# A change to a kernel

A Trainium2 kernel in raw Bass. Each change is traced through the code before it is run; then its result is given, and at the end why.

## The inputs

From the reference program:

~~~python
D_MODEL = 1024
BATCH = 1
SEQ = 256
DEPTH = 2
HEAD_DIM = 64
Q_BLOCK = 128
NSA_HEADS = 8
NSA_KV_HEADS = 2
CMP_LEN = 32
CMP_STRIDE = 16
CMP_HIDDEN = 256
SLC_LEN = 64
SLC_TOPN = 16
NSA_WINDOW = 512
FORCE_SCORE = 1e4
SB_HEADS = 4
SWA_HEADS = 4
SWA_KV_HEADS = 2
SWA_WINDOW = 128
NUM_BUCKETS = 32
MAX_DISTANCE = 128
N_BIAS_HEADS = NSA_HEADS + SWA_HEADS
D_FF = 2816
NORM_EPS = 1e-6
NEG_INF = -1e30
N_BRANCHES = 3
SPLIT_SIZES = (
    NSA_HEADS * HEAD_DIM,
    NSA_KV_HEADS * HEAD_DIM, NSA_KV_HEADS * HEAD_DIM,
    NSA_KV_HEADS * HEAD_DIM, NSA_KV_HEADS * HEAD_DIM,
    NSA_KV_HEADS * HEAD_DIM, NSA_KV_HEADS * HEAD_DIM,
    3 * NSA_HEADS,
    SB_HEADS * HEAD_DIM, SB_HEADS * HEAD_DIM, SB_HEADS * HEAD_DIM,
    SWA_HEADS * HEAD_DIM, SWA_KV_HEADS * HEAD_DIM, SWA_KV_HEADS * HEAD_DIM,
    N_BRANCHES * D_MODEL,
)
D_IN = sum(SPLIT_SIZES)
SPLIT_POINTS = tuple(int(p) for p in np.cumsum(SPLIT_SIZES)[:-1])
CHUNK = 64
N_MEM = 256
D_MIX = D_MODEL
def setup_inputs(seed=0):
    out = dict(first_inputs(seed))
    for name, value in second_inputs(seed + 1).items():
        if name != "x":
            out[name + "_2"] = value
    return out
def setup_inputs(seed=0):
    import zlib
    import numpy as np
    out = dict(_drawn_inputs(seed))
    spreads = {}
    factors = {'nsa_q_norm': 5.378,
     'nsa_k_norm': 4.363,
     'swa_q_norm': 8.0,
     'swa_k_norm': 3.403,
     'swa_sinks': 3.377,
     'gla_norm_g_2': 8.0,
     'b_s_2': 3.865,
     'sgu_ln_g_2': 5.336,
     'sgu_ln_b_2': 6.545,
     'b_router_2': 3.273}
    for name, (base, spread) in spreads.items():
        noise = np.random.default_rng([zlib.crc32(name.encode()), seed]).standard_normal(out[name].shape)
        drawn = base * np.exp(spread * noise) if base else spread * noise
        out[name] = __import__('jax').numpy.asarray(drawn.astype(out[name].dtype))
    for name, factor in factors.items():
        out[name] = (out[name] * factor).astype(out[name].dtype)
    return out
~~~

## The kernel

This version passes the check below. Parts that the changes do not touch are left out, as marked.

~~~python
import math
from contextlib import ExitStack, contextmanager
import numpy as np
import concourse.bass as bass
from concourse import mybir
F32 = mybir.dt.float32
F32R = mybir.dt.float32r
ALU = mybir.AluOpType
ACT = mybir.ActivationFunctionType
AX = mybir.AxisListType
P = 128
S = 256
T = S // P
D = 1024
K = D // P
# ... lines 16 to 19 left out
HD = 64
D_IN = 5656
W1 = [256] * 9 + [24] + [256] * 13
N1 = len(W1)
OFF1 = [sum(W1[:j]) for j in range(N1)]
D_IN2 = 2576
N2 = 11
SLOTS = 4
ESLOTS = 6
SLOT = 2048
NE = 16
DE = 512
NG_ = 4
EG = NE // NG_
SEATS = 64
NCMP = 15
(SQ_, SK_, NQ, KS, KW, VS, VW, WQ, WK, KC, WV, VC, NG, SV_, BG) = (
    0, 256, 512, 1024, 1152, 1280, 1408, 1536, 1792, 1920, 2048, 2176, 2304, 2328, 2584)
GQ, GK, GV, GR, GA, SU, SV2 = 0, 256, 512, 1024, 1536, 1552, 2064
COLS2 = [(GA, 16), (GK, 256), (GQ, 256), (SV2, 256), (SV2 + 256, 256), (GV, 256), (GV + 256, 256),
         (GR, 256), (GR + 256, 256), (SU, 256), (SU + 256, 256)]
NUNIT = N2 + 8
WIDTH2 = [K * n for _, n in COLS2] + [SLOT] * 8
AHEAD = (11, 12, 13, 14)
ROW_A, ROW_D = 11 + len(AHEAD), 8
def taken_at(l, i):
    if i in AHEAD and l:
        return "a", 12 + AHEAD.index(i)
    own = N2 + 4 if l == 0 else N2
    if i < own or i == 15:
        return ("d", l * ROW_D + (min(i, own) + 1) // 2) if i % 2 else ("a", l * ROW_A + i // 2 + 1)
    return "a", l * ROW_A + (own + 1) // 2 + 1 + ((16, 17, 18) if l == 0 else (18, 16, 17)).index(i)
ALPHA = (2.0 * L) ** 0.25
V_F1, V_MIX, V_F2, V_POS, V_QN, V_KN, V_WQN, V_WKN, V_GN, V_BS = 0, 8, 16, 24, 40, 41, 42, 43, 44, 48
VL = 52
(O_ID, O_MB, O_MS, O_MC, O_MCN, O_SB, O_SBN, O_U, O_ONE, O_REV, O_CHO, O_NTH, O_FOLD) = (
    0, 128, 384, 640, 670, 700, 1084, 1468, 1596, 1724, 1852, 1854, 1982)
CONW = 1998
NLOAD = 5
COPIES = 16
UNITS = [(0, 0, 0, 4), (1, 0, 0, 4), (0, 1, 0, 2), (1, 1, 0, 2), (0, 1, 2, 2), (1, 1, 2, 2), (2, 0, 0, 2), (2, 1, 0, 2)]
NU = len(UNITS)
T_Q, T_KS, T_KW, T_WQ, T_WK, T_SQ, T_SK = 0, 4, 5, 6, 8, 9, 11
class Count:
    def __init__(self):
        self.v, self.n = 0, 0
    def mark(self):
        return self.v, self.n
    def back(self, m):
        self.v, self.n = m
    def turn(self, m, i, per):
        self.v = m[0] + i * per
    def after(self, m, count, per):
        self.v, self.n = m[0], m[1] + count * per
class Splits(Count):
    def __init__(self):
        super().__init__()
        self.first, self.last = None, 1
    def enter(self):
        self.first, self.start = self.n, 1 - self.last
    def leave(self):
        self.last = self.start if (self.n - 1 - self.first) % 3 == 0 else 1 - self.start
        self.first = None
    def buffer(self, pair, third):
        if self.first is None:
            self.last = 1 - self.last
            return pair[:, self.last, :]
        i = (self.n - 1 - self.first) % 3
        return third if i == 2 else pair[:, self.start if i == 0 else 1 - self.start, :]
class Ring(Count):
    def __init__(self):
        super().__init__()
        self.f, self.loads, self.slot, self.experts = 0, [0] * ESLOTS, 0, None
    def next(self):
        i = 0 if self.experts is None else (self.n - self.experts) % ESLOTS
        if self.experts is None:
            self.slot = self.n % SLOTS
        else:
            self.slot = (self.experts + i) % SLOTS if i < SLOTS else i
        self.n += 1
        self.loads[self.slot] += 1
        return self.slot
    def skip(self, count):
# ... lines 103 to 109 stand in the diff
        later = self.experts is not None and self.n - self.experts > SLOTS
        return self.v + self.n - (ESLOTS - SLOTS if later else 0)
    def mark(self):
        return self.v, self.n, self.f, list(self.loads)
# ... lines 114 to 120 stand in the diff
class Steps(Count):
    def __init__(self, eng, sem):
        super().__init__()
        self.eng, self.sem = eng, sem
    def put(self, ins):
        ins.then_inc(self.sem, 1)
        self.n += 1
    def settle(self):
        self.eng.wait_ge(self.sem, self.v + self.n)
    def link(self, ins):
        self.put(ins)
        self.settle()
def wait_apart(eng, sem, value, held, least):
    if not isinstance(value, int):
        value = eng.compute_val(value)
    eng.wait_ge(held, least)
    eng.wait_ge(sem, value)
@contextmanager
def loop(eng, count, *counters):
    before = [c.mark() for c, _ in counters]
    with eng.Fori(0, count) as i:
        for (c, per), m in zip(counters, before):
            c.turn(m, i, per)
        yield i
        for (c, per), m in zip(counters, before):
            assert c.n - m[1] == per, f"a turn has {c.n - m[1]} steps, not {per}"
    for (c, per), m in zip(counters, before):
        c.after(m, count, per)
def build(nc, a, out, con, hot_rev, vect, scratch):
    ctx = ExitStack()
    with ctx:
        def sb(name, shape, dtype=F32):
            return ctx.enter_context(nc.sbuf_tensor(name, shape, dtype))[:]
        def over(name, shape, at, dtype=F32R):
            return nc.alloc_sbuf_tensor_at(name, shape, dtype, offset=at).ap()
        def sem(name):
            return ctx.enter_context(nc.semaphore(name))
        CON = sb("CON", [P, CONW])
        IDENT = CON[:, O_ID:O_ID + P]
        X = sb("X", [P, T, D])
        at_tmp = nc.sbuf_base
        TMP = sb("TMP", [P, T, D])
        HTS = sb("HTS", [P, 2, K, S], F32R)
        HTH, HTL = HTS[:, 0], HTS[:, 1]
        at_ring = nc.sbuf_base
        sb("RING4", [P, SLOTS, SLOT])
        at_proj = nc.sbuf_base
        assert at_proj == at_ring + 4 * SLOTS * SLOT
        PROJ = sb("PROJ", [P, T, D_IN])
        at_tt = nc.sbuf_base
        TT = sb("TT", [P, 20, S])
        at_kd = nc.sbuf_base
        KD = sb("KD", [P, 2560])
        at_zs = nc.sbuf_base
        ZS = sb("ZS", [P, 4, 384])
        BIAS = sb("BIAS", [P, 12, S])
        BIASC = sb("BIASC", [P, 16, NCMP])
        RH = sb("RH", [P, 2, SLOT], F32R)
        at_pr = nc.sbuf_base
        PR = sb("PR", [P, 2, 4, S])
        at_pt = nc.sbuf_base
        PT = sb("PT", [P, 2, 2, 512])
        at_y = nc.sbuf_base
        Y = sb("Y", [P, T, D])
        LV = sb("LV", [P, VL + 2])
        VECT = sb("VECT", [P, L * VL])
        HS = sb("HS", [64, 2, 256])
        HST = sb("HST", [P, 2, 64])
        HSTV = sb("HSTV", [P, 2, 4, 32])
        KCN = sb("KCN", [64, 2, HD])
        KCT = sb("KCT", [P, 64])
        VCB = sb("VCB", [P, 4, HD])
        at_pc = nc.sbuf_base
        PC = sb("PC", [P, 16, 32])
        SMALL = sb("SMALL", [P, 512])
        SINK = sb("SINK", [P, L, 4])
        NEGH = sb("NEGH", [P, 64])
        EPS = sb("EPS", [P, 2])
        WAB = sb("WAB", [17, S])
        AT = sb("AT", [32, S])
# ... lines 201 to 221 left out
        RINGS = over("RINGS", [P, ESLOTS, SLOT], at_ring, F32)
        RL = over("RL", [P, ESLOTS, SLOT], at_ring)
# ... lines 224 to 263 left out
        def main_rows(e):
            return slice(64 * (e % 2), 64 * (e % 2) + 64)
# ... lines 266 to 279 left out
        ring_full = [sem(f"ring_full{i}") for i in range(ESLOTS)]
# ... lines 281 to 368 left out
        gl_cum = sem("gl_cum")
        gl_exp = sem("gl_exp")
        kdec_ready = sem("kdec_ready")
        kv_ready = sem("kv_ready")
        state_ready = sem("state_ready")
        go_ready = sem("go_ready")
        go_sq = sem("go_sq")
        unit_a = sem("unit_a")
        unit_d = sem("unit_d")
        go_taken = sem("go_taken")
        few_ms = sem("few_ms")
        few_rstd = sem("few_rstd")
        gelu_ready = sem("gelu_ready")
        sv_centred = sem("sv_centred")
        sv_sq = sem("sv_sq")
        vn_ready = sem("vn_ready")
        mix_ready = sem("mix_ready")
        layer_in = sem("layer_in")
        ws_copied = sem("ws_copied")
        lngb_in = sem("lngb_in")
        qk_a = sem("qk_a")
        qk_d = sem("qk_d")
        xs_ready = sem("xs_ready")
        xm_ready = sem("xm_ready")
        xe_ready = sem("xe_ready")
        xp_ready = sem("xp_ready")
        xt_ready = sem("xt_ready")
        xt_a = sem("xt_a")
        xo_ready = sem("xo_ready")
        xo_h = sem("xo_h")
        xo_l = sem("xo_l")
        rt_in = sem("rt_in")
        rt_exp = sem("rt_exp")
        rt_cols = sem("rt_cols")
        rt_ready = sem("rt_ready")
        oh_ready = sem("oh_ready")
        pos_ready = sem("pos_ready")
        crowd_known = sem("crowd_known")
        seat_ready = sem("seat_ready")
        seat_tr = sem("seat_tr")
        seat_taken = sem("seat_taken")
        xh_ready = sem("xh_ready")
        xl_ready = sem("xl_ready")
        gather_ready = sem("gather_ready")
        seat_a = sem("seat_a")
        scatter_ready = sem("scatter_ready")
        rests_copied = sem("rests_copied")
        fold_ready = sem("fold_ready")
        gate_silu = sem("gate_silu")
        hid_rows = sem("hid_rows")
        hid_tr = sem("hid_tr")
        eh_h = sem("eh_h")
        eh_l = sem("eh_l")
        y_half = sem("y_half")
        y_h = sem("y_h")
        y_l = sem("y_l")
        out_stored = sem("out_stored")
        act_step = sem("act_step")
        dve_step = sem("dve_step")
        pool_step = sem("pool_step")
        def tr1(l, k):
            return l * 5 + k
        def tr2(l, k):
            return 5 * L + l * 4 + k + (1 if l + k else 0)
        MEM_TR = 5 * L + 1
        def version(block, l, k):
            return 3 * L * block + 3 * l + k
        def rows_src(block, l):
            return l if block == 0 else L + l
        x_view = a["x"][0].rearrange("(t p) n -> p t n", p=P)
        out_view = out[0].rearrange("(t p) n -> p t n", p=P)
        block = ctx.enter_context(nc.Block())
        @block.sync
        def _(sp):
            ring = Ring()
            sp.dma_start(IDENT, con[:, O_ID:O_ID + P]).then_inc(ident_loaded, 16)
            sp.dma_start(VECT, vect).then_inc(vect_loaded, 16)
            def load(src, shape_fn):
                slot = ring.next()
                sp.wait_ge(chunks_done, ring.free())
# ... lines 449 to 459 stand in the diff
            def rows(w, l, r0, n=D):
                src = w[l, bass.ds(r0, 2 * P), :].rearrange("(k p) n -> p k n", p=P)
                load(src, lambda r: r[:, 0:2 * n].rearrange("p (k n) -> p k n", n=n))
            def many(count, fn):
                for j in range(count):
                    fn(j)
            def swiglu(l, n):
                def pair(j):
                    cols(a[n + "_w_gate"], l, j * 256, 256)
                    cols(a[n + "_w_up"], l, j * 256, 256)
                many(FP, pair)
                many(FR, lambda j: rows(a[n + "_w_down"], l, j * 256))
            for l in range(L):
                swiglu(l, "ffn1")
                for j in range(N1):
                    cols(a["w_in"], l, OFF1[j], W1[j])
                    if j in (12, 13):
                        for i in range(2):
                            src = a[f"nsa_cmp_{'kv'[j - 12]}_w1"][l, i * 1024:(i + 1) * 1024, :].rearrange("(k p) n -> p k n", p=P)
                            load(src, lambda r: r.rearrange("p (k n) -> p k n", n=256))
                    if j == 15:
                        for kv in ("k", "v"):
                            src = a[f"nsa_cmp_{kv}_w2"][l].rearrange("(k p) n -> p k n", p=P)
                            load(src, lambda r: r[:, 0:2 * HD].rearrange("p (k n) -> p k n", n=HD))
                rows(a["w_up_nsa"], l, 0)
                rows(a["w_up_nsa"], l, 256)
                rows(a["w_up_sb"], l, 0)
                rows(a["w_up_swa"], l, 0)
                many(4, lambda j: rows(a["w_out"], l, j * 256))
                swiglu(l, "ffn2")
            for l in range(L):
                for j in range(9):
                    cols(a["w_in_2"], l, *COLS2[j])
                load(a["w_s_2"][l].rearrange("g t s -> t g s"),
                     lambda r: r[:, 0:512].rearrange("p (g s) -> p g s", s=P))
                for j in range(9, N2):
                    cols(a["w_in_2"], l, *COLS2[j])
                if l == 0:
                    many(4, lambda j: cols(a["wk_x_2"], l, j * 256, 256))
                for j in (0, 1) if l == 0 else (0, 3, 1):
                    cols(a["wv_x_2"], l, j * 256, 256)
                many(4, lambda j: rows(a["w_out_2"], l, j * 256))
                for j in (2, 3) if l == 0 else (2,):
                    cols(a["wv_x_2"], l, j * 256, 256)
                many(4, lambda j: cols(a["wq_x_2"], l, j * 256, 256))
                many(4, lambda j: rows(a["wo_x_2"], l, j * 256))
                if l == 0:
                    cols(a["wk_x_2"], 1, 0, 256)
                src_r = a["w_router_2"].rearrange("(i p k) n -> p i (k n)", p=P, k=4)
                load(src_r, lambda r: r[:, 0:K * NE].rearrange("p (i n) -> p i n", i=2))
                if l == 0:
                    cols(a["wk_x_2"], 1, 256, 256)
                    cols(a["wk_x_2"], 1, 512, 256)
                def downs(e):
                    for j in range(2):
                        load(a["w_down_2"][l, e, j * 256:(j + 1) * 256, :].rearrange("(p k) n -> p (k n)", p=P), lambda r: r)
                ring.experts = ring.n
                for e in range(NE):
                    for n in ("w_gate_2", "w_up_2"):
                        for i in range(2):
                            load(a[n][l, e, i * 512:(i + 1) * 512, :].rearrange("(p k) n -> p (k n)", p=P), lambda r: r)
                    if e:
                        downs(e - 1)
                downs(NE - 1)
                ring.experts = None
                if l == 0:
                    cols(a["wk_x_2"], 1, 768, 256)
        @block.gpsimd
        def _(pool):
            steps = Steps(pool, pool_step)
            nc.gpsimd.memset(NEGH, -0.5).then_inc(zeroed, 1)
            nc.gpsimd.memset(EPS, 1e-5).then_inc(zeroed, 1)
            nc.gpsimd.dma_start(RB, a["rel_bias"]).then_inc(consts_loaded, 16)
            nc.gpsimd.dma_start(HOTR, hot_rev).then_inc(consts_loaded, 16)
            pool.wait_ge(ring_full[0], 16)
            nc.gpsimd.dma_start(CON[:, P:CONW], con[:, P:CONW]).then_inc(consts_loaded, 16)
            nc.gpsimd.dma_start(SINK.rearrange("p l h -> p (l h)"),
                                a["swa_sinks"].rearrange("l h -> (l h)").rearrange("(o n) -> o n", o=1).to_broadcast([P, L * 4])).then_inc(consts_loaded, 16)
            nc.gpsimd.dma_start(BR, a["b_router_2"].rearrange("(o n) -> o n", o=1).to_broadcast([P, NE])).then_inc(consts_loaded, 16)
            nc.gpsimd.memset(PC, 0.0).then_inc(zeroed, 1)
            nc.gpsimd.memset(AT, 1.0).then_inc(zeroed, 1)
            nc.gpsimd.memset(VCB, 0.0).then_inc(zeroed, 1)
            pool.wait_ge(zeroed, 2)
            def mix_rstd(n):
                pool.wait_ge(squares_ready, n + 1)
                steps.link(nc.gpsimd.tensor_scalar(SMALL[:, 2:4], SMALL[:, 0:2], 1.0 / D, 1e-6, ALU.mult, ALU.add))
                nc.gpsimd.tensor_tensor(SMALL[:, 4:6], SMALL[:, 2:4], NEGH[:, 0:2], ALU.pow).then_inc(rstd_ready, 1)
            for l in range(L):
                mix_rstd(version(0, l, 0))
                if l == 0:
                    pool.wait_ge(bias_row, 1)
                    nc.gpsimd.dma_start(scratch.rearrange("r h n -> h r n"), spread(VBIAS, 1, COPIES)).then_inc(bias_stored, 16)
                    pool.wait_ge(bias_stored, 16)
                    for q in range(0, P, COPIES):
                        pool.wait_ge(chunks_done, SLOTS + 7 + q // COPIES)
                        nc.gpsimd.dma_start(BIAS[q:q + COPIES, :, :], bass.AP(tensor=scratch.tensor, offset=S - 1 - q,
                                                                              ap=[[12 * 512 - 1, COPIES], [512, 12], [1, S]])).then_inc(bias_loaded, 16)
                mix_rstd(version(0, l, 1))
                nc.gpsimd.memset(BTF.rearrange("p (m g n) -> p m g n", g=2, n=32)[:, :, :, NCMP:32], 0.0).then_inc(pads_zeroed, 1)
                for at, n in ((48, 24), (72, 12)):
                    pool.wait_ge(head_ms, 2 * l + at // 72 + 1)
                    nc.gpsimd.tensor_tensor(SMALL[:, at + 48:at + 48 + n], SMALL[:, at:at + n], NEGH[:, 0:n], ALU.pow).then_inc(head_rstd, 1)
                pool.wait_ge(few_ms, l + 1)
                nc.gpsimd.tensor_tensor(SMALL[0:64, 141:142], SMALL[0:64, 140:141], NEGH[0:64, 0:1], ALU.pow).then_inc(few_rstd, 1)
                mix_rstd(version(0, l, 2))
            for l in range(L):
                for k in range(3):
                    pool.wait_ge(x_rows, 2 * version(1, l, k) + 2)
                    if k == 0:
                        nc.gpsimd.dma_start(WAB[0:16, :], a["w_a2_2"][l]).then_inc(layer_in, 16)
                        nc.gpsimd.dma_start(WAB[16:17, :], a["b_a_2"][bass.ds(l, 1), :]).then_inc(layer_in, 16)
                        nc.gpsimd.dma_start(SGB[:, 0, :], a["sgu_ln_g_2"][bass.ds(l, 1), :].to_broadcast([P, 512])).then_inc(layer_in, 16)
                        nc.gpsimd.dma_start(SGB[:, 1, :], a["sgu_ln_b_2"][bass.ds(l, 1), :].to_broadcast([P, 512])).then_inc(layer_in, 16)
                    for i, n in enumerate(("ln_g_2", "ln_b_2")):
                        nc.gpsimd.dma_start(LNGB[:, i, :], a[n][bass.ds(l, 1), k, :].to_broadcast([P, D])).then_inc(lngb_in, 16)
                    if k == 0:
                        pool.wait_ge(few_ms, L + 2 * l + 1)
                        nc.gpsimd.tensor_tensor(SMALL[:, 184:192], SMALL[:, 168:176], NEGH[:, 0:8], ALU.pow).then_inc(few_rstd, 1)
                        pool.wait_ge(few_ms, L + 2 * l + 2)
                        nc.gpsimd.tensor_tensor(SMALL[:, 176:184], SMALL[:, 160:168], NEGH[:, 0:8], ALU.pow).then_inc(few_rstd, 1)
        @block.tensor
        def _(pe):
            ring = Ring()
            mm = nc.tensor.matmul
            splits = Splits()
            def take():
                slot = ring.next()
                pe.wait_ge(ring_full[slot], ring.full())
                return RINGS[:, slot, :]
            def split_products(width, early, items, ht=None, half=None, between=None, gate=None, rounded_first=True, per_bank=2):
                slot = ring.next()
                splits.n += 1
                pe.wait_ge(wh_ready, splits.v + splits.n)
                listed = items(splits.buffer(RH, RH3)[:, 0:width], RL[:, slot, 0:width])
                def rounded(dst, a_, b_, start, stop, left):
                    mm(dst, a_[0], b_[0], start=start, stop=False)
                    mm(dst, a_[0], b_[1], start=False, stop=False) if left else mm(dst, a_[1], b_[0], start=False, stop=False)
                def rest(dst, a_, b_, start, stop, left):
                    return mm(dst, a_[1], b_[0], start=False, stop=stop) if left else mm(dst, a_[0], b_[1], start=False, stop=stop)
                def rows_rest(dst, a_, b_, start, stop, left):
                    return mm(dst, a_[0], b_[1], start=False, stop=stop) if left else mm(dst, a_[1], b_[0], start=False, stop=stop)
                def weights_rest(dst, a_, b_, start, stop, left):
                    return mm(dst, a_[1], b_[0], start=False, stop=stop) if left else mm(dst, a_[0], b_[1], start=False, stop=stop)
                def rows_rounded_first(items, n, per):
                    if per == 2:
                        pe.wait_ge(wl_ready, splits.v + splits.n)
                    for i, item in enumerate(items):
                        if i % per == 0:
                            pe.wait_ge(ht_h, n * 4 + i // per + 1)
                        dst, a_, b_, start, stop, left = item
                        mm(dst, a_[0], b_[0], start=start, stop=False)
                        if per == 2:
                            weights_rest(dst, a_, b_, start, False, left)
                    for i, item in enumerate(items):
                        if i % per == 0:
                            ht_wait(n, i // per)
                        dst, a_, b_, start, stop, left = item
                        made = rows_rest(dst, a_, b_, start, stop and per == 2, left)
                    if per > 2:
# ... lines 619 to 634 left out
                if half is not None:
                    last.then_inc(half, 1)
# ... lines 637 to 648 left out
            def to_column_parts(bank, n=None, rounded_first=True):
                slot = ring.next()
# ... lines 651 to 656 left out
                wh, wl = (w.rearrange("p (k n) -> p k n", n=256) for w in (splits.buffer(RH, RH3), RL[:, slot, :]))
# ... lines 658 to 709 left out
            def add_rows(bank, lhs, k0, first, end, tiles=T, half=None, gate=None, ht=None):
                order = [(k, t) for t in range(tiles) for k in range(2)] if half is not None else [(k, t) for k in range(2) for t in range(tiles)]
# ... lines 712 to 716 left out
                split_products(SLOT, 4 if half is not None else 4 * tiles, items, ht, half=half, gate=gate, per_bank=8)
            def transpose_rows(src, n, bank=0):
                for b in range(4):
                    for k in range(2):
                        for t in range(T):
                            last = nc.tensor.transpose(PS[:, bank + b, k * S + t * P:k * S + (t + 1) * P],
                                                       src[:, t, (2 * b + k) * P:(2 * b + k + 1) * P], IDENT)
                    last.then_inc(tr_ready, 1)
            def in_order(k):
                return slice(k * P, (k + 1) * P)
            def fourth(k):
                return slice(k // 4 * 512 + k % 4, (k // 4 + 1) * 512, 4)
            def by_two(k):
                return slice(k // 2 * S + k % 2, (k // 2 + 1) * S, 2)
            def transpose_halves(src, n, rows, first, left=None, tail=1, upper=None, bank=0, block=in_order):
                pe.wait_ge(ht_l, n * 4 + 4)
                pe.wait_ge(rows, first)
                for b in range(4):
                    if b == 2 and upper is not None:
                        pe.wait_ge(unit_a, upper)
                    for k in range(2):
                        nc.tensor.transpose(PS[:, bank + b, k * S:k * S + P], src[:, 0, block(2 * b + k)], IDENT)
# ... lines 739 to 742 left out
                for b in range(4):
                    if b == 2 and left is not None:
                        pe.wait_ge(rows, first + tail)
                    for k in range(2):
                        last = nc.tensor.transpose(PS[:, bank + b, k * S + P:(k + 1) * S], src[:, 1, block(2 * b + k)], IDENT)
# ... lines 748 to 756 left out
            def swiglu(l, f):
# ... lines 758 to 781 left out
                for j in range(FR):
                    pe.wait_ge(hidden_ready, done + j + 3)
                    add_rows(low, GT, 2 * j, j == 0, j == FR - 1, half=rows_half if j == FR - 1 else None)
            def rows_product(lhs, nchunk, bank, k0=0, ht=None, half=None, gate=None):
                for j in range(nchunk):
                    if ht is not None and j:
                        ht_wait(ht, k0 // 2 + j)
                    add_rows(bank, lhs, k0 + 2 * j, j == 0, j == nchunk - 1, half=half if j == nchunk - 1 else None, gate=None if j else gate, ht=None if j else ht)
            pe.sem_inc(chunks_done, SLOTS)
            pe.wait_ge(ident_loaded, 16)
            for l in range(L):
# ... lines 793 to 996 left out
                rows_product(YT, 1, 0, k0=4, half=up_half)
                pe.wait_ge(rows_taken, l + 1)
                rows_product(YT, 1, 4, k0=6, half=up_half)
                n = tr1(l, 3)
                transpose_halves(Y, n, merged_rows, 3 * l + 1, (merged_rows, 3 * l + 2), 2)
                rows_product(HT, 4, 4, ht=n, half=rows_half)
                swiglu(l, 1)
            def layer(l):
# ... lines 1005 to 1022 left out
                for i in range(15 if l == 0 else N2):
# ... lines 1024 to 1049 left out
                    if i == 7:
# ... lines 1051 to 1054 left out
                        for c in range(4):
                            t, half = c // 2, 64 * (c % 2)
                            for h in range(4):
                                o, at = 64 * (h % 2), (c // 2) * S + (h // 2) * P
                                last = mm(PS[o:o + 64, 2 + c % 2, at:at + P], KDEC[half:half + 64, t, h * HD:(h + 1) * HD],
                                          PROJ2[half:half + 64, t, GV + h * P:GV + (h + 1) * P], start=True, stop=True)
                        last.then_inc(kv_ready, 1)
                    if i == 8:
                        pe.wait_ge(state_ready, l * 4 + 4)
                        for c in range(4):
                            t, half = c // 2, 64 * (c % 2)
                            for h in range(4):
                                o = 64 * (h % 2)
                                last = mm(PS[half:half + 64, 4 + 2 * (h % 2) + t, (h // 2) * P:(h // 2 + 1) * P], TT[o:o + 64, h // 2, c * 64:(c + 1) * 64],
# ... lines 1069 to 1096 left out
                rows_product(HT, 4, 4, half=rows_half, gate=lambda: taken(16))
# ... lines 1098 to 1130 left out
                def projected(j):
# ... lines 1132 to 1134 left out
                    add_rows(4, HT, 2 * j, j == 0, j == 3, half=rows_half if j == 3 else None)
# ... lines 1136 to 1167 left out
                slot = ring.next()
# ... lines 1169 to 1203 left out
                def stacked(bank, i, j):
                    slot = ring.next()
                    splits.n += 1
                    pe.wait_ge(wh_ready, splits.v + splits.n)
                    wh, wl = (w.rearrange("p (k n) -> p k n", n=DE) for w in (splits.buffer(RH, RH3), RL[:, slot, :]))
# ... lines 1209 to 1222 left out
                def down_last(e):
# ... lines 1224 to 1230 left out
                    split_products(SLOT, 2, items, half=y_half)
# ... lines 1232 to 1240 left out
                def gather(g, half):
                    for k in range(4 * half, 4 * half + 4):
                        if half:
                            pe.wait_ge(seat_a, 8 * (l * NG_ + g) + k - 3)
                        at = slice(k * P, (k + 1) * P)
# ... lines 1246 to 1376 left out
        def _(act):
# ... lines 1378 to 1405 left out
            def split_first():
                slot = ahead.next()
                splits.n += 1
                half = SLOT // 2
                act.wait_ge(ring_full[slot], ahead.full())
                act.wait_ge(first_rounded, 1)
                A(splits.buffer(RH, RH3)[:, half:SLOT], RINGS[:, slot, half:SLOT], ACT.Copy).then_inc(wh_ready, 1)
            def split(width=SLOT, back=2):
                slot = ahead.next()
                splits.n += 1
                act.wait_ge(ring_full[slot], ahead.full())
                act.wait_ge(chunks_done, ahead.v + SLOTS + ahead.n - back)
                A(splits.buffer(RH, RH3)[:, 0:width], RINGS[:, slot, 0:width], ACT.Copy).then_inc(wh_ready, 1)
            def split_router():
                slot = ahead.next()
                splits.n += 1
                act.wait_ge(ring_full[slot], ahead.full())
                act.wait_ge(chunks_done, ahead.v + SLOTS + ahead.n - 2)
                pair = splits.buffer(RH, RH3)[:, 0:2 * NE * K].rearrange("p (k n) -> p k n", n=2 * NE)
                A(pair[:, :, 0:NE], RINGS[:, slot, 0:NE * K].rearrange("p (k n) -> p k n", n=NE), ACT.Copy).then_inc(wh_ready, 1)
# ... lines 1426 to 1602 left out
            for l in range(L):
# ... lines 1604 to 1655 left out
                    chunk()
                    take_unit(18)
                    split()
                ht_copy(tr2(l, 1), HT, V_GN, 4)
                chunk()
                take_unit(16)
                split()
                for j in range(3):
                    chunk()
                    split()
                deviations(l, 0)
                chunk()
                split()
                chunk()
                take_unit(17)
                if l == 0:
                    split()
                ht_copy(tr2(l, 2), HT)
                if l:
                    split()
                if l == 0:
                    chunk()
                    take_unit(18)
                    split()
                def take_query(j):
                    A(TT[:, 2 * j:2 * j + 2, :], PS[:, 0 if j else 7, :].rearrange("p (k n) -> p k n", k=2), ACT.Copy).then_inc(qk_a, 1)
                def head_exp(h):
                    act.wait_ge(xm_ready, l * 4 + h + 1)
                    for t in range(T):
                        last = A(PR[:, t, h, :], PS[:, 2 + h % 2, t * S:(t + 1) * S], ACT.Exp, scale=1.0 / 16,
                                 bias=SMALL[:, 208 + 2 * h + t:209 + 2 * h + t], accum_out=SMALL[:, 216 + 2 * h + t:217 + 2 * h + t])
                    last.then_inc(xe_ready, 1)
                def take_weights(h, bank):
                    act.wait_ge(xt_ready, l * 4 + h + 1)
                    A(PXT[:, :, h, :], PS[:, bank, :].rearrange("p (b n) -> p b n", b=2), ACT.Copy).then_inc(xt_a, 1)
                def round_output(h, bank):
                    act.wait_ge(xo_ready, l * 4 + h + 1)
                    A(HTH[:, 2 * h:2 * h + 2, :], PS[:, bank, :].rearrange("p (k n) -> p k n", k=2), ACT.Copy).then_inc(xo_h, 1)
                chunk()
                take_query(0)
                split()
                chunk()
                split()
                head_exp(0)
                chunk()
                take_query(2)
                split()
                head_exp(1)
                take_weights(0, 4)
                chunk()
                split()
                head_exp(2)
                take_weights(1, 5)
                round_output(0, 6)
                take_weights(2, 4)
                head_exp(3)
                round_output(1, 0)
                chunk()
                split()
                take_weights(3, 1)
                round_output(2, 2)
                chunk()
                split()
                round_output(3, 3)
                chunk()
                splits.enter()
                if l == 0:
                    split()
                    ring.n += 1
                    deviations(l, 1)
                    split_router()
                    split(back=3)
                    chunk()
                    take_ahead(11, 2)
                else:
                    split_router()
                    ring.n += 1
                    deviations(l, 1)
                    ahead.experts = ahead.n
                    split()
# ... lines 1736 to 1749 stand in the diff
                    split(back=3)
                    chunk()
                    take_ahead(12, 5)
                split(back=3)
                def hidden_rounded(e, tiles):
                    act.wait_ge(hid_tr, l * NE + e + 1)
                    A(EH[0][:, :, 0:tiles * P], PS[:, 2:2 + tiles, :].rearrange("p b n -> p (b n)").rearrange("p (k n) -> p k n", k=4), ACT.Copy).then_inc(eh_h, 1)
                def expert(e, tiles, left=True, more=True):
                    chunk()
                    if left:
                        hidden_rounded(e - 1, tiles)
                    split(back=3)
                    chunk()
                    if left:
                        act.wait_ge(hid_rows, l * NE + e)
                    A(ESIL[:, 0:tiles, :], PS[:, 0:tiles, :], ACT.Silu).then_inc(gate_silu, 1)
                    split(back=3)
                    if left:
                        chunk()
                        split(back=3)
                        chunk()
                        split(back=3)
                    chunk()
                    split(back=3)
                    chunk()
                    if more:
                        split(back=3)
                wait_apart(act, crowd_known, l + 1, consts_loaded, 16 * NLOAD)
                crowded = act.value_load(CROWDED[0:1, 0:1], min_val=0, max_val=1)
                before = [c.mark() for c in (ring, ahead, splits)]
                with act.If(crowded < 1):
                    def gathered(g, half):
                        for k in range(4 * half, 4 * half + 4):
                            act.wait_ge(gather_ready, 8 * (l * NG_ + g) + k + 1)
                            A(XS[:, k].rearrange("p j n -> p (j n)"), PS[:, GBANK[k % 4], :], ACT.Copy).then_inc(seat_a, 1)
                    def seats(g):
                        act.wait_ge(seat_tr, l * NG_ + g + 1)
                        for e in range(2):
                            A(SEL[main_rows(e), g % 2, :, e, :], PS[main_rows(e), 1, 0:2 * P].rearrange("p (q n) -> p q n", q=2), ACT.Copy)
                        A(SEATT[:, g].rearrange("p t n -> p (t n)"), PS[:, 1, 2 * P:4 * P], ACT.Copy).then_inc(seat_taken, 1)
                    def group_rows(g):
                        A(YSEAT[g][0], PS[:, 4:6, :], ACT.Copy).then_inc(y_h, 1)
                    def hidden_copy(e, bank):
                        act.wait_ge(hid_tr, l * NE + e + 1)
                        A(EH[0][:, :, 0:P], PS[:, bank, :].rearrange("p (k n) -> p k n", k=4), ACT.Copy).then_inc(eh_h, 1)
                    def rests(e, dst, bank):
                        A(dst, PS[:, bank, :], ACT.Copy).then_inc(rests_copied, 1)
                    def seated(e):
                        g, j = e // EG, e % EG
                        chunk()
                        split(back=3)
                        chunk()
                        rests(e, CORG, 0)
                        split(back=3)
                        if e:
                            hidden_copy(e - 1, 7)
                        chunk()
                        split(back=3)
                        chunk()
                        rests(e, CORU, 2)
                        act.wait_ge(fold_ready, 2 * (l * NE + e) + 1)
                        A(ESIL[main_rows(e), 0, :], PS[main_rows(e), 0, :], ACT.Silu).then_inc(gate_silu, 1)
                        split(back=3)
                        if j == 0:
                            seats(g)
                        if e == 0:
                            return
                        chunk()
                        split(back=3)
                        if j == EG - 1 and g < NG_ - 1:
                            gathered(g + 1, 0)
                        chunk()
                        if j == EG - 1 and g < NG_ - 1:
                            gathered(g + 1, 1)
                        if j == 0:
                            group_rows(g - 1)
                        if e < NE - 1:
                            split(back=3)
                    if l == 0:
                        chunk()
# ... lines 1830 to 1875 left out
        def _(dve):
# ... lines 1877 to 1901 left out
            def split(width=SLOT):
                slot = ahead.next()
                splits.n += 1
                dve.wait_ge(wh_ready, splits.v + splits.n)
                TTn(RL[:, slot, 0:width], RINGS[:, slot, 0:width], splits.buffer(RH, RH3)[:, 0:width].bitcast(F32), ALU.subtract).then_inc(wl_ready, 1)
            def split_router():
                slot = ahead.next()
# ... lines 1909 to 1911 left out
                TTn(pair[:, :, NE:2 * NE], RINGS[:, slot, 0:NE * K].rearrange("p (k n) -> p k n", n=NE), pair[:, :, 0:NE].bitcast(F32),
# ... lines 1913 to 1948 left out
            def swiglu(l, f, gains, after):
                v = version(0, l, 2 * f)
                low, high = (4, 0) if f == 0 else (0, 4)
                if l + f == 0:
                    dve.wait_ge(first_loaded, 16)
                    V.tensor_copy(RH[:, 0, 0:SLOT // 2], RINGS[:, 0, 0:SLOT // 2]).then_inc(first_rounded, 1)
# ... lines 1955 to 1994 left out
            for l in range(L):
# ... lines 1996 to 2038 left out
                def outputs(u):
# ... lines 2040 to 2042 left out
                    src = PS[:, 6, 0:2 * nj * HD].rearrange("p (g j d) -> p g j d", g=2, d=HD)
# ... lines 2044 to 2048 left out
                    if kind != 1:
                        TTn(y, src, co, ALU.mult).then_inc(o_taken, 1)
                        return
                    part = YD[:, 0:2 * nj * HD].rearrange("p (g j d) -> p g j d", g=2, d=HD)
                    TTn(part, src, co, ALU.mult).then_inc(o_taken, 1)
# ... lines 2054 to 2057 left out
                def blocks(kv):
                    for g in range(2):
                        for par in range(2):
                            q = slice(64 * par, 64 * par + 64)
                            tok = PS[q, 7, g * S:(g + 1) * S].rearrange("p (m s) -> p s m", s=16)[:, par::2, :]
                            for half in range(2):
                                last = TTn(BT[q, kv, 8 * half:8 * half + 8, 32 * g:32 * g + NCMP], tok[:, :, half:half + NCMP],
                                           spread(LV[q, V_POS + 8 * half:V_POS + 8 * half + 8], 2, NCMP), ALU.add)
# ... lines 2066 to 2716 left out
~~~

## The check

Each version is built for the chip and then run in the instruction-level simulator with its race detector on. The run must end, and the outputs must be finite and agree with the reference within bounds. A version can fail by a data race, a semaphore race, a deadlock, NaN or inf, wrong values, a read of memory that it has not written, or a refusal by the build. The simulator fills memory that was never written with NaN and refuses most reads of bytes that still belong to an earlier tile.

## Change 1, to the kernel above

~~~diff
--- before.py
+++ after.py
@@ -103,7 +103,7 @@
         for _ in range(count):
             self.next()
     def full(self):
-        return self.f + 16 * self.loads[self.slot]
+        return self.f + 32 * self.loads[self.slot]
     def done(self):
         return self.v + SLOTS + self.n
     def free(self):
@@ -114,7 +114,7 @@
     def back(self, m):
         self.v, self.n, self.f, self.loads = m[0], m[1], m[2], list(m[3])
     def turn(self, m, i, per):
-        self.v, self.f = m[0] + i * per, m[2] + i * (16 * per // ESLOTS)
+        self.v, self.f = m[0] + i * per, m[2] + i * (32 * per // ESLOTS)
     def after(self, m, count, per):
         self.v, self.n, self.f = m[0], m[1] + count * per, m[2]
         self.loads = [x + count * per // ESLOTS for x in m[3]]
@@ -449,11 +449,13 @@
                 if ring.n == 1:
                     dst, half = shape_fn(RINGS[:, slot, :]), K // 2
                     sp.dma_start(dst[:, 0:half, :], src[:, 0:half, :]).then_inc(first_loaded, 16)
-                    sp.dma_start(dst[:, half:K, :], src[:, half:K, :]).then_inc(ring_full[slot], 16)
+                    sp.dma_start(dst[:, half:K, :], src[:, half:K, :]).then_inc(ring_full[slot], 32)
                     return
                 if ring.n == 3:
                     sp.wait_ge(ring_full[0], 16)
-                sp.dma_start(shape_fn(RINGS[:, slot, :]), src).then_inc(ring_full[slot], 16)
+                dst = shape_fn(RINGS[:, slot, :])
+                for half in (slice(0, P // 2), slice(P // 2, P)):
+                    sp.dma_start(dst[half], src[half]).then_inc(ring_full[slot], 16)
             def cols(w, l, c0, n):
                 src = w[l].rearrange("(k p) n -> p k n", p=P)[:, :, bass.ds(c0, n)]
                 load(src, lambda r: r[:, 0:src.shape[1] * n].rearrange("p (k n) -> p k n", n=n))
@@ -1736,14 +1738,14 @@
                 def rows_rounded(t):
                     act.wait_ge(x_rows, 2 * version(1, l, 2) + t + 1)
                     A(quarters(XH[:, t, :]), by_four(X[:, t, :]), ACT.Copy).then_inc(xh_ready, 1)
+                rows_rounded(0)
                 ht_copy(tr2(l, 3), HT)
-                rows_rounded(0)
+                rows_rounded(1)
                 chunk()
                 A(RLT, PS[0:2 * NE, 4, 0:S], ACT.Copy).then_inc(rt_cols, 1)
                 A(EPS[:, 1:2], EPS[:, 0:1], ACT.Exp)
                 act.wait_ge(rt_in, l + 1)
                 A(SMALL[:, 256:288], SMALL[:, 256:288], ACT.Exp).then_inc(rt_exp, 1)
-                rows_rounded(1)
                 split(back=3)
                 if l == 0:
                     ahead.experts = ahead.n
~~~

### Trace

1. The hunks, in order.
- `Ring.full()`: the threshold on `ring_full[slot]` goes from 16 to 32 per load.
- `Ring.turn()`: the per-turn offset `f` goes from `16 * per // ESLOTS` to `32 * per // ESLOTS`.
- `load`, first chunk (`ring.n == 1`): the upper half of slot 0 increments `ring_full[0]` by 32 in one DMA.
- `load`, other chunks: one DMA becomes two, partitions 0:64 and 64:128 of `RINGS[:, slot, :]`, each adding 16 to `ring_full[slot]`.
- ScalarE: `rows_rounded(0)` moves before `ht_copy(tr2(l, 3), HT)`, and `rows_rounded(1)` moves to just after it. These read `X`, write `XH`, wait on `x_rows` and increment `xh_ready`.

2. Do the counts of `full()` match the increments? Slot 0: load n=1 brings 32, so `loads[0]=1` and `full()=32`. Load n=5 (slot 0 again) brings 16+16, total 64, and `full()=32*2=64`. Slot 1: load n=2 gives 32 against `full()=32`. Every load adds 32, so the last load of a slot, k, gives 32k on both sides. The totals agree.

3. `turn()`: with `per = 6`, each slot gets one load per turn and `f` grows by `32*6//6 = 32`. With `per = 12`, two loads and 64. `after()` counts loads rather than increments and needs no change. The two are consistent.

4. Can a `full()` wait be met early by the two halves sharing one semaphore? The wait is for 32k, which needs both DMAs of load k, unless load k+1 of the same slot is in flight. Load k+1 is held by `sp.wait_ge(chunks_done, ring.free())` until the chunk in that slot has been consumed, and the consumers waited on 32k first. So only the two halves of load k can fill the count, and both are required.

5. Is an increment of 32 on one DMA legal? The Trainium skill, DMA: Bandwidth & Descriptors, states that a completion increment may be a larger multiple of 16, and that for HWDGE the issuing sequencer adds the excess. It also states that the sequencer's share is written at once, without waiting for data, and that only the full count means the data has landed. So `ring_full[0]` can stand at 16 just after issue and reaches 32 only on completion. The value 16 is now in the middle of one DMA's increment.

6. Which waits on `ring_full` do not go through `full()`? Two printed lines keep a literal value:
- GpSimd: `pool.wait_ge(ring_full[0], 16)`.
- SyncE: `if ring.n == 3: sp.wait_ge(ring_full[0], 16)`.

Before the change, 16 was exactly the first DMA's whole increment. Now the first increment is 32, and the next cannot come until n=5, which SyncE issues after its own wait at n=3. The semaphore's completion values run 0, 32, then 48 or 64. No DMA completes at 16. Both waits name a partial count of a single DMA, met by the sequencer's excess or by whichever engines finish first.

7. What do those two waits guard? GpSimd next loads `CON[:, P:CONW]`, `SINK` and `BR`, which signal `consts_loaded`, and memsets `PC`, `AT` and `VCB`. None of these touches `RINGS`. SyncE next loads slot 2 (`n % SLOTS = 2`), disjoint from slot 0 and covered by `chunks_done`. The waits pace traffic, so no data hazard follows. The fault lies in the waits themselves, which no longer match a completed increment. They are reached at the very start of the run on every schedule.

8. Shapes of the halved DMAs: `dst[half]` and `src[half]` slice dim 0. The sources `(k p) n -> p k n`, `g t s -> t g s`, the router `p i (k n)` and the experts `(p k) n -> p (k n)` all lead with 128. Each half has 64 partitions, which gives 16 engines, and the partition comes from dim 0. These are legal.

9. The ScalarE reorder. `rows_rounded(t)` carries its own wait `x_rows >= 2*version(1,l,2)+t+1`, so the read of `X[:, t, :]` stays ordered after its writer. The order 0 then 1 is kept, so the `xh_ready` counts mean the same. Could the earlier wait deadlock? The transposes that `ht_copy` waits on appear to need those same rows, so `x_rows` would not depend on `ht_copy`. The lines that increment `x_rows` are left out. `rows_rounded(1)` now writes `XH[:, 1, :]` before `chunk()`, the `RLT` copy and the `rt_in` wait. The definition of `XH`, and anything it overlays, is left out, so whether `chunk()` protected that write cannot be decided from the printed lines.

10. Weighing. The `full()` counts, the loop offsets and the DMA shapes close. The moved `XH` writes are an open possibility, and only late in the run. The waits for 16 on `ring_full[0]`, whose first increment is now 32 from one DMA, are met in the first chunks on every schedule and fall inside an unfinished increment. The forecast is a semaphore race reported at the GpSimd or SyncE wait. A pass remains possible if the detector accepts a threshold below a whole increment.

Verdict before the run: it fails with a semaphore race (chance of passing: 36 in 100).

### Result

The version failed with a semaphore race.

~~~text
SemaphoreRace: SP (I-93) waits for semaphore $100 ring_full0 >= 16, which can be met part-way through SP (I-87) (incremented it to 32): on hardware the wait may pass before all of it has landed.
~~~

## Trying a fix

Step 6 found this fault. I-93 is SyncE's literal `sp.wait_ge(ring_full[0], 16)`, and I-87 is the first chunk's DMA, whose increment became 32. The repair must name the whole 32, there and in GpSimd's identical literal `pool.wait_ge(ring_full[0], 16)`.

~~~diff
--- before.py
+++ after.py
@@ -453,5 +453,5 @@
                     return
                 if ring.n == 3:
-                    sp.wait_ge(ring_full[0], 16)
+                    sp.wait_ge(ring_full[0], 32)
                 dst = shape_fn(RINGS[:, slot, :])
                 for half in (slice(0, P // 2), slice(P // 2, P)):
@@ -534,5 +534,5 @@
             nc.gpsimd.dma_start(RB, a["rel_bias"]).then_inc(consts_loaded, 16)
             nc.gpsimd.dma_start(HOTR, hot_rev).then_inc(consts_loaded, 16)
-            pool.wait_ge(ring_full[0], 16)
+            pool.wait_ge(ring_full[0], 32)
             nc.gpsimd.dma_start(CON[:, P:CONW], con[:, P:CONW]).then_inc(consts_loaded, 16)
             nc.gpsimd.dma_start(SINK.rearrange("p l h -> p (l h)"),
~~~

Both waits now need the first DMA's full 32. The fifth load's increments follow SyncE's wait and, through `chunks_done`, the consumers' waits for 32, so GpSimd's wait is safe too. No new deadlock arises, since the first load waits for neither. The remaining risk is the moved `rows_rounded` writes to `XH`, whose overlay is left out, and any literal wait on `ring_full` in left-out lines. A pass is more likely than not. Chance of passing: 75 in 100.

The patched version passed the check.

The run confirms that waits for 32 satisfy the check, and it shows neither race nor deadlock from the moved `rows_rounded` calls or from a literal wait in left-out lines (not run on a chip). For the check the patch cures the fault: each wait again covers the first DMA's whole increment. It gives up no part of the change. GpSimd's edit was not tested alone, so its need is not proven by a run.

## Why change 1 failed

The deciding rule is the message's own: a wait must not be met part-way through an increment. The Trainium skill, DMA: Bandwidth & Descriptors, agrees that only the full count means that the data has landed. Before the change that DMA added 16, so both literal waits named its whole count.

On a chip the waits can pass early. The third load and GpSimd's next printed instructions touch nothing in slot 0, and SyncE's later reloads of that slot wait on `chunks_done` as well. The slot's printed readers wait on `full()` or `first_loaded`, or on `wh_ready`, which ScalarE's printed copies raise only after a `full()` wait. Only pacing would likely be lost.

On a chip. Only the checker objects to this; by the code and the pages no harm to the result on a chip follows (not run).

The trace in hindsight. Steps 5 and 6 decided it and hold in what decides, though step 5's value of 16 just after issue is an inference: the page gives immediate writing for the 16 − k share and does not say when the excess is added. Step 9 rested on left-out lines (the increments of `x_rows`, the definition of `XH`) and left the earlier `XH[:, 1, :]` write open. The patched version keeps that reorder, and the check finds no race or deadlock there. Step 4's shared semaphore for the two halves and step 8's 64-partition DMAs also stand in the patched version. The doubt in step 10 is settled: the detector refuses a threshold that can be met part-way through one DMA's increment.

To carry over. When the completion increment of a DMA changes, list every wait on that semaphore on every engine, including literal values that bypass a helper such as `full()`, and check that none can be met part-way through a DMA's increment.
